# A transformer stack with memory values and several attention variants

A Trainium2 kernel in raw Bass, and a series of changes to it. Each change is traced through the code, then its result is given.

The sync queue streams weight units into four slots of `w_raw`; ScalarE copies them to `w_hi`, VectorE forms the remainder `w_lo`, and PE multiplies with three matmuls per chunk into PSUM banks. Stages take alternate sides of the eight banks: `side[0]` on ScalarE, VectorE and PE chooses between banks 0 to 3 and 4 to 7, and a stair stage also borrows three banks of the old side. RMS statistics go through ScalarE squares, a Pool sum over chunks, a PE matmul with `ones`, and ScalarE's `Ln` and `Exp` into `rstd` or `rstd_mem`. VectorE scales accumulators, forms the low parts of activations whose high parts ScalarE writes, and updates the residual `xT`. All order between engines comes from counted semaphores such as `unit_done`, `h_ready`, `sq_pooled`, `ln_done` and `col_ready`.

## The inputs

The reference program's inputs, by name, type and shape:

~~~text
x: float32 [1, 512, 1024]
mem: float32 [1, 256, 1024]
w_in_a: float32 [1, 1024, 1536]
sink_a: float32 [1, 12]
w_in_b: float32 [1, 1024, 2560]
rpb_b: float32 [1, 12, 15, 31]
t5_table: float32 [32, 12]
w_mem_kv: float32 [2, 1024, 512]
w_out: float32 [2, 1024, 1024]
w_gu: float32 [2, 1024, 5632]
w_down: float32 [2, 2816, 1024]
norm_mix_pre: float32 [2, 1024]
norm_mix_post: float32 [2, 1024]
norm_mem: float32 [2, 1024]
norm_ffn_pre: float32 [2, 1024]
norm_ffn_post: float32 [2, 1024]
norm_mix_g_2: float32 [1, 1024]
w_in_2: float32 [1, 1024, 5888]
b_gate_2: float32 [1, 2048]
w_up_dil_2: float32 [1, 256, 1024]
w_up_sb_2: float32 [1, 512, 1024]
w_out_2: float32 [1, 1024, 1024]
norm_mlp_g_2: float32 [1, 1024]
w_mlp_in_2: float32 [1, 1024, 4096]
w_mlp_out_2: float32 [1, 4096, 1024]
norm_final_g_2: float32 [1024]
~~~

## The kernel

This version passes the check below. Parts that the changes do not touch are left out, as marked.

~~~python
import math
from contextlib import ExitStack
import numpy as np
import concourse.bass as bass
from concourse import mybir
P = 128
D = 1024
S = 512
DC = D // P
HD = 64
MEM = 256
FF = 2816
FC = FF // P
GRID = 64
EPS = 1e-6
NEG = -1e30
BIG = 3e38
N_HEADS = 12
N_SB = 8
G_MIX_PRE, G_MIX_POST, G_MEM, G_FFN_PRE, G_FFN_POST = (16 * n for n in range(5))
G_MIX2, G_MLP2, G_FINAL, G_BIAS = 80, 88, 96, 104
N_GAINS = 120
class Stage:
    def __init__(self, tiles, width=S, stair=False):
        self.tiles, self.width, self.stair = tiles, width, stair
    def after(self, k):
        return self.tiles[k][-1][0] + 1
def program(nc, t, out):
    F32, F32R = mybir.dt.float32, mybir.dt.float32r
    ALU, ACT, AX = mybir.AluOpType, mybir.ActivationFunctionType, mybir.AxisListType
    units = []
    def unit(src, chunks):
        units.append((src, chunks))
        return len(units) - 1
    def tiles_of(w, n, first=0):
        return [[(unit(w[first + i], DC), 0, DC)] for i in range(n)]
    def value_units(w, groups):
        return [[unit(w[g][half], DC) for half in range(2)] for g in range(groups)]
    def split_tiles(w, n, pieces):
        return [[(unit(w[i][:, c:c + m, :], m), c, m) for c, m in pieces] for i in range(n)]
# ... lines 41 to 64 left out
    N_UNITS = len(units)
    with ExitStack() as ctx:
        at = [(nc.sbuf_base + 31) // 32 * 32]
        def place(name, shape, dt=F32, offset=None):
            size = 4 * int(np.prod(shape[1:]))
            if offset is None:
                offset = at[0]
                at[0] += (size + 31) // 32 * 32
            return nc.alloc_sbuf_tensor_at(name, shape, dt, offset=offset)
# ... lines 74 to 83 left out
        K = 1024
# ... lines 85 to 142 left out
        rden = place("rden", [P, 4, 2])
        one_hot = place("one_hot", [32, S], F32, high + 12 * K)
        table = place("table", [32, N_HEADS], F32, high + 14 * K)
        window = place("window", [N_HEADS, S], F32, high + 15 * K)
        toeplitz = place("toeplitz", [N_HEADS, S], F32, high + 17 * K)
        assert at[0] <= nc.sbuf_usable_end, at[0]
        ps = [ctx.enter_context(nc.psum_tensor(f"bank{i}", [P, 512], F32)) for i in range(8)]
        def sem(name):
            return ctx.enter_context(nc.semaphore(name))
        w_loaded = [sem(f"w_loaded{i}") for i in range(4)]
        w_hi_done, w_split, unit_done = sem("w_hi_done"), sem("w_split"), sem("unit_done")
        acc_read_act, merged = sem("acc_read_act"), sem("merged")
        consts_in, mem_in, table_in = sem("consts_in"), sem("mem_in"), sem("table_in")
        x_in = [sem(f"x_in{i}") for i in range(4)]
        consts_set, ones_set = sem("consts_set"), sem("ones_set")
        sq_done, sq_pooled, sq_summed = sem("sq_done"), sem("sq_pooled"), sem("sq_summed")
        ln_done, rstd_done, col_ready, col_read = sem("ln_done"), sem("rstd_done"), sem("col_ready"), sem("col_read")
        h_hi_done, h_ready = sem("h_hi_done"), sem("h_ready")
        x_ready, t_done = sem("x_ready"), sem("t_done")
        acc_read_dve = sem("acc_read_dve")
        act_done, prod_done, a_hi_done, a_ready = sem("act_done"), sem("prod_done"), sem("a_hi_done"), sem("a_ready")
        table_mm, table_set, table_out = sem("table_mm"), sem("table_set"), sem("table_out")
        bias_in = [sem(f"bias_in{i}") for i in range(4)]
        bias_set = sem("bias_set")
        s_ready, s_masked, p_exp = sem("s_ready"), sem("s_masked"), sem("p_exp")
# ... lines 168 to 174 left out
        def slot(tensor, u):
            return tensor[:, u % 4, :units[u][1] * P]
        def stat_count(n):
            return 7 * n
        def bank_of(st, side, k):
            new, old = 4 * (side % 2), 4 * ((side + 1) % 2)
            if not st.stair:
                return ps[new + k % 4]
            return ps[new + k] if k < 4 else ps[old + k - 3] if k < 7 else ps[new + (k - 7) % 4]
        def bank_before(st, k):
            if not st.stair or k >= 11:
                return k - 4
            return k - 7
        class Step:
            def __init__(self, pair, pair_no, qtile, pieces, vs, biased):
                self.pair, self.pair_no, self.qtile, self.pieces, self.vs = pair, pair_no, qtile, pieces, vs
                self.biased = biased
                self.first, self.last = qtile == 0, qtile == 3
                self.width = sum(both[0]["width"] for both in pieces)
        def rows(half):
            return slice(64 * half, 64 * half + 64)
# ... lines 196 to 262 left out
        S_LAG_T, S_LAG_V = 2, 3
        def prob_of(phase, s, half):
            return prob_bufs[phase][2 * (s % 3) + half]
        def pt_of(phase, s, half):
            return pt_bufs[phase][2 * (s % 2) + half]
        STICK = {0: (0, 0, 0), 1: (1, 0, 512), 3: (1, 384, 896), 2: (2, 0, 1024)}
        STICK_BANKS = [(0, 512), (512, 512), (1024, 256)]
        block = ctx.enter_context(nc.Block())
        @block.sync
        def _(sp):
            def load(u):
                src, chunks = units[u]
                if u >= 4:
                    sp.wait_ge(unit_done, u - 3)
                sp.dma_start(slot(w_raw, u), src.rearrange("p c j -> p (c j)")).then_inc(w_loaded[u % 4], 16)
            for part in range(4):
                cs = slice(2 * part, 2 * part + 2)
                sp.dma_start(xT[:, cs, :], t["xT"][:, cs, :]).then_inc(x_in[part], 16)
                if part < 3:
                    load(part)
            sp.dma_start(memT[:, :, :], t["memT"]).then_inc(mem_in, 16)
            for u in range(3, N_UNITS):
                load(u)
            for c in range(DC):
                sp.wait_ge(y_ready, c + 1)
                sp.dma_start(out[:, c, :], y_buf[:, c, :]).then_inc(y_out, 16)
            sp.wait_ge(y_out, 16 * DC)
        @block.gpsimd
        def _(pool):
            nc.gpsimd.memset(ones[:, :], 1.0).then_inc(ones_set, 1)
            nc.gpsimd.memset(raw[:, 1, :P], -1.0).then_inc(consts_set, 1)
            nc.gpsimd.memset(zero_bias[:, :], 0.0).then_inc(consts_set, 1)
            nc.gpsimd.memset(eps[:, :], EPS).then_inc(consts_set, 1)
            def sum_streamed(n):
                pool.wait_ge(sq_summed, n)
                for c in range(DC - 1):
                    pool.wait_ge(sq_done, DC * n + c + 1)
                    if c == 0:
                        made = nc.gpsimd.tensor_copy(sq_sum[:, :], sq[:, 0, :])
                    else:
                        pool.wait_ge(sq_pooled, stat_count(n) + c)
                        made = nc.gpsimd.tensor_tensor(sq_sum[:, :], sq_sum[:, :], sq[:, c % 2, :], ALU.add)
                    made.then_inc(sq_pooled, 1)
            def sum_kept(n, kept, width):
                pool.wait_ge(sq_summed, n)
                for c in range(1, DC):
                    pool.wait_ge(sq_done, DC * n + c + 1)
                    first = kept[:, 0, :] if c == 1 else sq_sum[:, :width]
                    if c > 1:
                        pool.wait_ge(sq_pooled, stat_count(n) + c - 1)
                    nc.gpsimd.tensor_tensor(sq_sum[:, :width], first, kept[:, c, :], ALU.add).then_inc(sq_pooled, 1)
            sum_kept(0, sq_x, S)
            pool.wait_ge(table_set, 1)
            pool.dma_start(t["table_scratch"], toeplitz[:, :].rearrange("h (o s) -> h o s", o=1)
                           .to_broadcast([N_HEADS, P, S])).then_inc(table_out, 16)
            sum_kept(1, sq_mem, MEM)
            pool.wait_ge(table_out, 16)
            pool.wait_ge(consts_in, 96)
            masked = [0]
            loads = [0, 0, 0, 0]
            def biases(phase):
                before = masked[0]
                through = []
                for st in attention[phase]:
# ... lines 327 to 330 left out
                for pair in range(len(through)):
                    if pair >= ring or before:
                        pool.wait_ge(s_masked, through[pair - ring] if pair >= ring else before)
                    for half in range(2):
                        h, slot = 2 * pair + half, 2 * (pair % ring) + half
                        loads[slot] += 1
                        if phase == 0:
                            src = bass.AP(tensor=t["table_scratch"].tensor, offset=P * S * h + 127,
                                          ap=[[S - 1, P], [1, 384]])
                            pool.dma_start(bias_window[:, slot, 1:385], src).then_inc(bias_in[slot], 16)
                            for c in (0, 385):
                                nc.gpsimd.tensor_copy(bias_window[:, slot, c:c + 1],
                                                      sinks[:, h:h + 1]).then_inc(bias_set, 1)
                        elif phase == 1:
                            loads[slot] += 1
# ... lines 346 to 348 left out
                        else:
                            pool.dma_start(bias[:, slot, :], t["alibi"][h]).then_inc(bias_in[slot], 16)
                    if phase == 1:
                        for half in range(2):
                            slot = 2 * (pair % ring) + half
                            pool.wait_ge(bias_in[slot], 16 * loads[slot])
                            view = bias_grid[:, slot, :].rearrange("p (e c) -> p e c", c=GRID)
                            mask = grid_mask[:, :].rearrange("p (o c) -> p o c", o=1).to_broadcast([P, 14, GRID])
                            nc.gpsimd.tensor_tensor(view, view, mask, ALU.add).then_inc(bias_set, 1)
            for layer in range(2):
                biases(layer)
                sum_streamed(2 + 4 * layer)
                pool.wait_ge(h_ready, DC * (4, 6)[layer] - 1)
                sum_kept(3 + 4 * layer, sq_x, S)
                sum_streamed(4 + 4 * layer)
                pool.wait_ge(h_ready, DC * (5, 7)[layer] - 1)
                sum_kept(5 + 4 * layer, sq_x, S)
            biases(2)
            for h in range(N_SB):
                L = prob[:, h % 2, :]
# ... lines 369 to 377 left out
        def _(act):
# ... lines 379 to 389 left out
            def hi_to(u):
                while ahead[0] <= min(u, N_UNITS - 1):
                    v = ahead[0]
                    act.wait_ge(w_loaded[v % 4], 16 * (v // 4 + 1))
                    nc.scalar.copy(slot(w_hi, v), slot(w_raw, v)).then_inc(w_hi_done, 1)
                    ahead[0] += 1
            def dense(st, read=lambda k, acc, done: None, early=0):
                for k in range(len(st.tiles)):
                    for u, _, _ in st.tiles[k]:
                        hi_to(u + 2)
                    if k == len(st.tiles) - 1:
                        hi_to(st.after(k) + 1 + early)
                    read(k, bank_of(st, side[0], k), st.after(k))
                side[0] += 1
            def values(groups, read):
                for g, us in enumerate(groups):
                    for u in us:
                        hi_to(u + 2)
                    act.wait_ge(unit_done, us[-1] + 1)
                    read(g, [ps[4 * (side[0] % 2) + kt] for kt in range(4)])
                    side[0] += 1
            def square_streamed(n, c, src):
                if c >= 2:
                    act.wait_ge(sq_pooled, stat_count(n) + c - 1)
                elif n:
                    act.wait_ge(sq_summed, n)
                nc.scalar.activation(sq[:, c % 2, :], src, ACT.Square).then_inc(sq_done, 1)
            def lead(c, src, dst, gain):
                nc.scalar.activation(dst, src, ACT.Copy, scale=gains[:, gain + c:gain + c + 1]).then_inc(h_hi_done, 1)
            def statistic(n, dst, acc, width=S):
                act.wait_ge(sq_summed, n + 1)
                if n_dve[0]:
                    act.wait_ge(acc_read_dve, n_dve[0])
                if n_x[0]:
                    act.wait_ge(x_ready, n_x[0])
                nc.scalar.activation(dst[:, :width], acc[:, :width], ACT.Ln, bias=eps[:, 0:1],
                                     scale=1.0 / D).then_inc(ln_done, 1)
                act.wait_ge(ln_done, n + 1)
                nc.scalar.activation(dst[:, :width], dst[:, :width], ACT.Exp, scale=-0.5).then_inc(rstd_done, 1)
            def read_f(n, f, at_, gain):
                def read(k, acc, done):
                    act.wait_ge(unit_done, done)
                    square_streamed(n, k, acc[:, :])
                    if k < 4:
                        nc.scalar.activation(f[:, at_ + k, :], acc[:, :], ACT.Copy,
                                             scale=gains[:, gain + k:gain + k + 1]).then_inc(acc_read_act, 1)
                return read
            def leads(n, gain, split):
                for c in range(DC):
                    act.wait_ge(x_ready, n_x[0] - DC + c + 1)
                    lead(c, xT[:, c, :], h_hi[:, c, :], gain)
                    if c < 2:
                        act.wait_ge(sq_summed, n)
                    nc.scalar.activation(sq_x[:, c, :], xT[:, c, :], ACT.Square).then_inc(sq_done, 1)
                    if c == 4:
                        hi_to(split)
            def columns(k_at, dst, n):
                def read(k, acc, done):
                    if k == k_at:
                        cols[0] += 1
                        act.wait_ge(col_ready, cols[0])
                        nc.scalar.activation(dst[:, :n], ps[4 * ((side[0] + 1) % 2)][:, :n], ACT.Copy).then_inc(col_read, 1)
                return read
            cols = [0]
            def logs_and_exps():
                act.preload_act_table_set("natural_log_exp_and_others")
# ... lines 456 to 484 left out
                    if 0 <= d < n and steps[d].last:
                        act.wait_ge(pv_done, pv[0] + d + 1)
                        nc.scalar.copy(o_hi[:, steps[d].pair, :], ps[6 + steps[d].pair_no % 2][:, :]).then_inc(o_hi_done, 1)
                pv[0] += n
            masked, turned, pv = [0], [0], [0]
            act.wait_ge(consts_in, 96)
            act.wait_ge(consts_set, 3)
            logs_and_exps()
            for c in range(DC):
                if c % 2 == 0:
                    act.wait_ge(x_in[c // 2], 16)
                lead(c, xT[:, c, :], h_hi[:, c, :], G_MIX_PRE)
                nc.scalar.activation(sq_x[:, c, :], xT[:, c, :], ACT.Square).then_inc(sq_done, 1)
                if c == 1:
                    hi_to(1)
                if c == 3:
                    hi_to(2)
            hi_to(3)
            statistic(0, rstd, ps[4])
            act.wait_ge(mem_in, 16)
            for c in range(DC):
                lead(c, memT[:, c, :], mh_hi[:, c, :], G_MEM)
                nc.scalar.activation(sq_mem[:, c, :], memT[:, c, :], ACT.Square).then_inc(sq_done, 1)
            def mem_values(layer):
                def read(g, accs):
                    for kt in range(2):
                        nc.scalar.activation(mv[:, layer, kt, :], accs[kt][:, :256], ACT.Copy,
                                             scale=col_mem[:, kt:kt + 1]).then_inc(acc_read_act, 1)
                return read
            def read_values(g, accs):
                for kt in range(4):
                    nc.scalar.activation(v_buf[:, kt, 256 * g:256 * g + 256], accs[kt][:, :256], ACT.Copy,
                                         scale=col[:, kt:kt + 1]).then_inc(acc_read_act, 1)
            def read_gate(k, acc, done):
                p, pair = k // 2 % 2, k // 2
                if k % 2 == 0:
                    act.wait_ge(acc_read_dve, n_dve[0] + k + 1)
                    nc.scalar.activation(act_out[:, p, :], act_out[:, p, :], ACT.Silu).then_inc(act_done, 1)
                else:
                    act.wait_ge(prod_done, n_prod[0] + pair + 1)
                    nc.scalar.copy(a_hi[:, pair, :], raw[:, p, :]).then_inc(a_hi_done, 1)
            for layer in range(2):
                if layer == 0:
                    turned_read = columns(7, col, 4)
                    def read_first(k, acc, done):
                        if k == 5:
                            statistic(1, rstd_mem, ps[4], MEM)
                        if k == 7:
                            act.wait_ge(col_ready, 2)
                        turned_read(k, acc, done)
                        if k == 7:
                            cols[0] += 1
                            nc.scalar.activation(col_mem[:, :], ps[4][:, 8:10], ACT.Copy).then_inc(col_read, 1)
                    dense(proj[0], read_first)
                    n_dve[0] += 6 + 8 + 2
                    dense(mem_k[0])
                    values(mem_v[0], mem_values(0))
                    n_dve[0] += 2
                    for c in range(DC):
                        lead(c, memT[:, c, :], mh_hi[:, c, :], G_MEM + 8)
                else:
                    dense(proj[1], columns(6, col, 4))
                    n_dve[0] += 14
                values(v_in[layer], read_values)
                if layer == 0:
# ... lines 550 to 579 left out
            for s in range(N_SB + 2):
                if s < N_SB:
                    L = prob[:, s % 2, :]
# ... lines 583 to 593 left out
                if 0 <= h < N_SB:
                    A = (prob[:, 2, :], pt1[:, :])[h % 2]
# ... lines 596 to 606 left out
            def read_gates(k, acc, done):
# ... lines 608 to 612 left out
                elif j == 3:
                    act.wait_ge(merged, q + 1)
                    nc.scalar.copy(a_hi[:, q, :], raw[:, 0, :]).then_inc(a_hi_done, 1)
            act.preload_act_table(ACT.Sigmoid)
            dense(gates, read_gates)
            n_dve[0] += 4 * DC
            logs_and_exps()
            def read_x(k, acc, done):
                act.wait_ge(x_ready, n_x[0] + k + 1)
                lead(k, xT[:, k, :], h_hi[:, k, :], G_MLP2)
                square_streamed(10, k, xT[:, k, :])
            dense(w_out2, read_x)
            n_x[0] += DC
            for hf in range(2):
                if hf == 0:
                    statistic(10, rstd, ps[4 * ((side[0] + 1) % 2)])
                def read_squared(k, acc, done):
                    act.wait_ge(prod_done, n_prod[0] + k + 1)
                    nc.scalar.copy(a_hi[:, k, :], raw[:, k % 2, :]).then_inc(a_hi_done, 1)
                dense(mlp_in[hf], read_squared)
                n_prod[0] += 16
                n_dve[0] += 16
                def read_x2(k, acc, done):
                    act.wait_ge(x_ready, n_x[0] + k + 1)
                    square_streamed(11, k, xT[:, k, :])
                if hf == 0:
                    dense(mlp_out[0])
                else:
                    dense(mlp_out[1], read_x2)
                n_x[0] += DC
            statistic(11, rstd, ps[4 * (side[0] % 2)])
        @block.vector
        def _(dve):
            ahead, side = [0], [0]
            n_h, n_prod, n_a, n_dve, n_silu, n_td, n_x = [0], [0], [0], [0], [0], [0], [0]
            def lo_to(u):
                while ahead[0] <= min(u, N_UNITS - 1):
                    v = ahead[0]
                    dve.wait_ge(w_hi_done, v + 1)
                    nc.vector.tensor_tensor(slot(w_lo, v), slot(w_raw, v), slot(w_hi, v).bitcast(F32),
                                            ALU.subtract).then_inc(w_split, 1)
                    ahead[0] += 1
            def dense(st, read=lambda k, acc, done: None, early=0):
                for k in range(len(st.tiles)):
                    for u, _, _ in st.tiles[k]:
                        lo_to(u + 2)
                    if k == len(st.tiles) - 1:
                        lo_to(st.after(k) + 1 + early)
                    read(k, bank_of(st, side[0], k), st.after(k))
                side[0] += 1
            def values(groups):
                for us in groups:
                    for u in us:
                        lo_to(u + 2)
                side[0] += len(groups)
            def trail(c, src, dst_hi, dst_lo, gain):
                dve.wait_ge(h_hi_done, n_h[0] + c + 1)
                nc.vector.scalar_tensor_tensor(dst_lo, src, gains[:, gain + c:gain + c + 1], dst_hi.bitcast(F32),
                                               ALU.mult, ALU.subtract).then_inc(h_ready, 1)
            def add_normed(n, f, at_, f_side, post, pre):
                def scaled(c):
                    if c < 4:
                        return f[:, at_ + c, :]
                    return act_out[:, c % 2, :]
                def scale(c):
                    if c < 4:
                        made = nc.vector.tensor_tensor(scaled(c), scaled(c), rstd[:, :], ALU.mult)
                    else:
                        made = nc.vector.scalar_tensor_tensor(scaled(c), ps[4 * (f_side % 2) + c - 4][:, :],
                                                              gains[:, post + c:post + c + 1], rstd[:, :],
                                                              ALU.mult, ALU.mult)
                    made.then_inc(t_done, 1)
                def add(c):
                    dve.wait_ge(t_done, n_td[0] + c + 1)
                    nc.vector.tensor_tensor(xT[:, c, :], xT[:, c, :], scaled(c), ALU.add).then_inc(x_ready, 1)
                dve.wait_ge(rstd_done, n + 1)
                scale(0)
                add(0)
                for c in range(DC):
                    if c + 1 < DC:
                        scale(c + 1)
                    trail(c, xT[:, c, :], h_hi[:, c, :], h_lo[:, c, :], pre)
                    if c + 1 < DC:
                        add(c + 1)
                n_td[0] += DC
                n_h[0] += DC
            def read_qk(q_tiles, dst):
                def read(k, acc, done):
                    dve.wait_ge(unit_done, done)
                    scale = HD ** -0.5 if k in q_tiles else 1.0
                    nc.vector.scalar_tensor_tensor(dst(k), acc[:, :], scale, rstd[:, :], ALU.mult,
                                                   ALU.mult).then_inc(acc_read_dve, 1)
                return read
            def softmax(phase, o_hi, o_lo):
                steps = attention[phase]
                n = len(steps)
                for s in range(n + S_LAG_V):
# ... lines 710 to 734 left out
                    if 0 <= d < n:
# ... lines 736 to 739 left out
                        if m > 1:
                            nc.vector.tensor_reduce(den[:, i, :], sums[:, i, :, :m], axis=AX.X, op=ALU.add).then_inc(den_done, 1)
                            dens[0] += 1
                            dve.wait_ge(den_done, dens[0])
# ... lines 744 to 747 left out
                        for half in range(2):
                            part = prob_of(phase, d, half)[:, :steps[d].width]
                            nc.vector.tensor_scalar(part, part, rden[:, i, half:half + 1], None, ALU.mult).then_inc(p_ready, 1)
                    d = s - S_LAG_V
                    if 0 <= d < n and steps[d].last:
                        st = steps[d]
                        o_count[0] += 1
                        dve.wait_ge(o_hi_done, o_count[0])
                        nc.vector.tensor_tensor(o_lo[:, st.pair, :], ps[6 + st.pair_no % 2][:, :],
                                                o_hi[:, st.pair, :].bitcast(F32), ALU.subtract).then_inc(o_ready, 1)
                turned[0] += sum(2 * len(x.pieces) for x in steps)
            masked, expd, dens, rdens, o_count, turned = [0], [0], [0], [0], [0], [0]
            def bias_load(phase, pair, half):
                return (2 * (pair % 2) + half, pair // 2 + 1) if phase == 0 else (half, 9 + pair + 1)
            dve.wait_ge(table_mm, 1)
            nc.vector.tensor_tensor(toeplitz[:, :], ps[0][:N_HEADS, :], window[:, :], ALU.add).then_inc(table_set, 1)
            dve.wait_ge(consts_in, 96)
            dve.wait_ge(consts_set, 3)
            for c in range(DC):
                trail(c, xT[:, c, :], h_hi[:, c, :], h_lo[:, c, :], G_MIX_PRE)
                if c == 1:
                    lo_to(1)
                if c == 3:
                    lo_to(2)
            n_h[0] += DC
            lo_to(3)
            for dst, src in ((neg_tri, raw[:, 0, :P]), (unseen, raw[:, 0, P:2 * P]), (neg_ones, raw[:, 1, :P])):
                nc.vector.tensor_copy(dst[:, :], src).then_inc(masks_rounded, 1)
            for c in range(DC):
                trail(c, memT[:, c, :], mh_hi[:, c, :], mh_lo[:, c, :], G_MEM)
            n_h[0] += DC
            def read_proj_a(k, acc, done):
                if k == 0:
                    dve.wait_ge(rstd_done, 1)
                if 6 <= k < 8:
                    dve.wait_ge(unit_done, done)
                    for kv in range(2):
                        for half in range(2):
                            nc.vector.tensor_tensor(k_buf[rows(half), 2 * (k - 6) + kv, :], acc[rows(kv), :],
                                                    rstd[rows(kv), :], ALU.mult).then_inc(acc_read_dve, 1)
                else:
                    read_qk(range(10), lambda k: q_buf[:, k if k < 6 else k - 2, :])(k, acc, done)
            def read_proj_b(k, acc, done):
                if k == 0:
                    dve.wait_ge(rstd_done, 6)
                read_qk((0, 1, 2, 3, 4, 5, 12, 13),
                        lambda k: k_buf[:, k - 6, :] if 6 <= k < 12 else q_buf[:, k if k < 6 else k - 6, :])(k, acc, done)
            def read_mem_k(layer):
                def read(k, acc, done):
                    dve.wait_ge(unit_done, done)
                    dve.wait_ge(rstd_done, 2)
                    nc.vector.tensor_tensor(mk[:, layer, k, :], acc[:, :MEM], rstd_mem[:, :],
                                            ALU.mult).then_inc(acc_read_dve, 1)
                return read
            def read_gate_up(k, acc, done):
                p, pair = k // 2 % 2, k // 2
                dve.wait_ge(unit_done, done)
                if k % 2 == 0:
                    nc.vector.tensor_tensor(act_out[:, p, :], acc[:, :], rstd[:, :], ALU.mult).then_inc(acc_read_dve, 1)
                else:
                    nc.vector.tensor_tensor(raw[:, p, :], acc[:, :], rstd[:, :], ALU.mult).then_inc(acc_read_dve, 1)
                    dve.wait_ge(acc_read_dve, n_dve[0] + k + 1)
                    dve.wait_ge(act_done, n_silu[0] + pair + 1)
                    nc.vector.tensor_tensor(raw[:, p, :], raw[:, p, :], act_out[:, p, :], ALU.mult).then_inc(prod_done, 1)
                    dve.wait_ge(a_hi_done, n_a[0] + pair + 1)
                    nc.vector.tensor_tensor(a_lo[:, pair, :], raw[:, p, :], a_hi[:, pair, :].bitcast(F32),
                                            ALU.subtract).then_inc(a_ready, 1)
            for layer in range(2):
# ... lines 816 to 822 left out
                        trail(c, memT[:, c, :], mh_hi[:, c, :], mh_lo[:, c, :], G_MEM + 8)
                    n_h[0] += DC
                values(v_in[layer])
                if layer == 0:
                    dense(mem_k[1], read_mem_k(1))
                    values(mem_v[1])
                    n_dve[0] += 4
                dve.wait_ge(table_out, 16)
                softmax(layer, h_hi, h_lo)
                n = 2 + 4 * layer
                dense(w_out[layer], early=1)
                add_normed(n, f_in_big, 0, side[0] - 1, G_MIX_POST + 8 * layer, G_FFN_PRE + 8 * layer)
                lo_to(w_out[layer].after(DC - 1) + 3)
                dve.wait_ge(rstd_done, n + 2)
                dense(gate_up[layer], read_gate_up)
                n_dve[0] += 2 * FC
                n_a[0] += FC
                n_prod[0] += FC
                n_silu[0] += FC
                dense(down[layer], early=1)
                add_normed(n + 2, f_in_h, 4, side[0] - 1, G_FFN_POST + 8 * layer, (G_MIX_PRE + 8, G_MIX2)[layer])
                lo_to(down[layer].after(DC - 1) + 3)
            dve.wait_ge(rstd_done, 10)
            dense(proj_dil, read_qk(range(6), lambda k: q_buf[:, k, :] if k < 6 else k2_buf[:, k - 6, :]))
            n_dve[0] += 12
            values(v_dil)
            softmax(2, o2_hi, o2_lo)
            dense(proj_sb, read_qk(range(4), lambda k: q_buf[:, k, :] if k < 4 else k2_buf[:, k - 4, :]))
            n_dve[0] += 8
            values(v_sb)
            nc.vector.tensor_copy(ident_r[:, :], ident[:, :]).then_inc(masks_rounded, 1)
            for s in range(N_SB + 2):
                if s < N_SB:
                    L = prob[:, s % 2, :]
                    for b, (c, w) in enumerate(STICK_BANKS):
                        dve.wait_ge(l_done, 3 * s + b + 1)
                        nc.vector.scalar_tensor_tensor(L[:, c:c + w], ps[3 * (s % 2) + b][:, :w], 0.0,
                                                       L[:, c:c + w], ALU.max, ALU.add).then_inc(l_set, 1)
                    dve.wait_ge(l_masked, 4 * (s + 1))
                    if s:
# ... lines 863 to 873 left out
            def read_gates(k, acc, done):
                q, j = k // 4, k % 4
                dve.wait_ge(unit_done, done)
                if j < 2:
                    nc.vector.tensor_tensor(act_out[:, j, :], acc[:, :], rstd[:, :], ALU.mult).then_inc(acc_read_dve, 1)
                    return
                dve.wait_ge(act_done, n_silu[0] + 2 * q + j - 1)
                nc.vector.tensor_tensor(raw[:, j - 2, :], acc[:, :], act_out[:, j - 2, :], ALU.mult).then_inc(acc_read_dve, 1)
                if j == 3:
                    dve.wait_ge(acc_read_dve, n_dve[0] + k + 1)
                    nc.vector.tensor_tensor(raw[:, 0, :], raw[:, 0, :], raw[:, 1, :], ALU.add).then_inc(merged, 1)
                    dve.wait_ge(a_hi_done, n_a[0] + q + 1)
                    nc.vector.tensor_tensor(a_lo[:, q, :], raw[:, 0, :], a_hi[:, q, :].bitcast(F32),
# ... lines 887 to 890 left out
            def read_x(k, acc, done):
                dve.wait_ge(unit_done, done)
                nc.vector.tensor_tensor(xT[:, k, :], xT[:, k, :], acc[:, :], ALU.add).then_inc(x_ready, 1)
                dve.wait_ge(x_ready, 4 * DC + k + 1)
                trail(k, xT[:, k, :], h_hi[:, k, :], h_lo[:, k, :], G_MLP2)
# ... lines 896 to 907 left out
            def add_x(k, acc, done):
                dve.wait_ge(unit_done, done)
                nc.vector.tensor_tensor(xT[:, k, :], xT[:, k, :], acc[:, :], ALU.add).then_inc(x_ready, 1)
# ... lines 911 to 920 left out
        def _(pe):
# ... lines 922 to 926 left out
            def wait_reads(counts):
                for s, n in zip((acc_read_act, acc_read_dve, x_ready), counts):
                    if n:
                        pe.wait_ge(s, n)
# ... lines 931 to 938 left out
            def end_side(act=0, dve=0, x=0, lent=0):
                borrowed[0] = n_dve[0] + lent if lent else 0
                n_act[0] += act
                n_dve[0] += dve
                n_x[0] += x
                freed.append((n_act[0], n_dve[0], n_x[0]))
                side[0] += 1
# ... lines 946 to 955 left out
            def dense(st, rhs, reads, wait_rhs=lambda chunk: None, hooks={}):
                begin_side()
                seen = 0
                for k, i, c in chunk_order(st):
                    u, first, m = st.tiles[k][i]
                    if i == 0 and c == 0 and bank_before(st, k) >= 0:
                        s, n = reads(bank_before(st, k))
                        pe.wait_ge(s, n)
                    if c == 0:
                        pe.wait_ge(w_split, u + 1)
                    chunk = first + c
                    if k == 0:
                        wait_rhs(chunk)
                    hi, lo = rhs(chunk) if st is not gates or k % 4 < 2 else (o2_hi[:, chunk, :], o2_lo[:, chunk, :])
                    acc = bank_of(st, side[0], k)[:, :st.width]
                    cols = slice(P * c, P * c + P)
                    w1, w2 = w_hi[:, u % 4, cols], w_lo[:, u % 4, cols]
                    start, end = i == 0 and c == 0, i == len(st.tiles[k]) - 1 and c == m - 1
                    mm(acc, w1, hi, start=start, stop=False)
                    mm(acc, w1, lo, start=False, stop=False)
                    last = mm(acc, w2, hi, start=False, stop=end)
                    if c == m - 1:
                        last.then_inc(unit_done, 1)
                    if (k, chunk) in hooks:
                        hooks[k, chunk]()
            def reads_of(sem_, base, counts=None):
                return lambda k: (sem_, base + (k + 1 if counts is None else sum(counts[:k + 1])))
# ... lines 983 to 999 left out
            def add_seven(n, acc):
                def add():
                    if n_norm[0]:
                        pe.wait_ge(ln_done, n_norm[0])
                    pe.wait_ge(sq_pooled, stat_count(n + 1))
                    mm(acc[:, :], ones[:, :], sq_sum[:, :], start=True, stop=False)
                return add
            def add_last(n, acc):
                pe.wait_ge(sq_done, DC * (n + 1))
                mm(acc[:, :], ones[:, :], sq[:, 1, :], start=False, stop=True).then_inc(sq_summed, 1)
                n_norm[0] += 1
            def add_all(n, acc, width=S):
                def add():
                    if n_norm[0]:
                        pe.wait_ge(ln_done, n_norm[0])
                    pe.wait_ge(sq_pooled, stat_count(n + 1))
                    mm(acc[:, :width], ones[:, :], sq_sum[:, :width], start=True, stop=True).then_inc(sq_summed, 1)
                    n_norm[0] += 1
                return add
            def turn_rms(n, src, tiles, acc, first=0):
                def turn():
                    pe.wait_ge(rstd_done, n + 1)
                    for kt in range(tiles):
                        last = mm(acc[:, first + kt:first + kt + 1], src[:, P * kt:P * kt + P], ident[:, 0:1],
                                  start=True, stop=True)
                    last.then_inc(col_ready, 1)
                    n_col[0] += 1
                return turn
            def wait_h(c):
                pe.wait_ge(h_ready, n_h[0] - DC + c + 1)
            def wait_a(n):
                def wait(c):
                    if c >= n - 2:
                        pe.wait_ge(a_ready, n_a[0] - n + c + 1)
                return wait
# ... lines 1035 to 1084 left out
            scored, ready, turned, copied, heads = [0], [0], [0], [0], [0]
            pe.wait_ge(table_in, 48)
            mm(ps[0][:N_HEADS, :], table[:, :], one_hot[:, :], start=True, stop=True).then_inc(table_mm, 1)
            pe.wait_ge(consts_in, 96)
            pe.wait_ge(consts_set, 3)
            pe.wait_ge(ones_set, 1)
            pe.wait_ge(table_set, 1)
            def h(c):
                return h_hi[:, c, :], h_lo[:, c, :]
            def a(c):
                return a_hi[:, c, :], a_lo[:, c, :]
            def mh(c):
                return mh_hi[:, c, :], mh_lo[:, c, :]
            for layer in range(2):
                n = 5 * layer
                old = 4 * ((side[0] + 1) % 2)
                if layer == 0:
                    n_h[0] += DC
                counts = [1] * 6 + [4] * 2 + [1] * 2 if layer == 0 else [1] * 14
                def turn_both():
                    pe.wait_ge(rstd_done, 2)
                    turn_rms(0, rstd, 4, ps[old])()
                    turn_rms(1, rstd_mem, 2, ps[old], 8)()
                hooks = {(3, 3): add_all(n, ps[old]), (6, 3): turn_rms(n, rstd, 4, ps[old])}
                if layer == 0:
                    hooks[5, 3] = add_all(1, ps[old], MEM)
                    hooks[7, 3] = turn_both
                    del hooks[6, 3]
                dense(proj[layer], h, reads_of(acc_read_dve, n_dve[0], counts), wait_h, hooks)
                end_side(dve=sum(counts), lent=sum(counts[:7]))
                if layer == 0:
                    n_h[0] += DC
                    dense(mem_k[0], mh, None, wait_h)
                    end_side(dve=2)
                    values(mem_v[0], mh_hi, mh_lo, 2)
                values(v_in[layer], h_hi, h_lo, 4)
                if layer == 0:
                    n_h[0] += DC
                    dense(mem_k[1], mh, None, wait_h)
                    end_side(dve=2)
                    values(mem_v[1], mh_hi, mh_lo, 2)
                softmax(layer)
                for inner in range(2):
# ... lines 1128 to 1130 left out
                    if inner == 0:
                        def wait_o(c):
                            if c >= DC - 2:
                                pe.wait_ge(o_ready, heads[0] - DC + c + 1)
                        dense(w_out[layer], h, reads_of(acc_read_act, n_act[0]), wait_o,
                              {last: add_seven(n, ps[old + 3])})
                    else:
                        dense(down[layer], a, reads_of(acc_read_act, n_act[0]), wait_a(FC),
                              {last: add_seven(n, ps[old + 3])})
                    end_side(act=4)
# ... lines 1141 to 1144 left out
                    if inner:
                        continue
                    dense(gate_up[layer], h, reads_of(acc_read_dve, n_dve[0]), wait_h, {(3, 3): add_all(n + 1, ps[new])})
                    n_a[0] += FC
                    end_side(dve=2 * FC, lent=7)
# ... lines 1150 to 1161 left out
            for s in range(N_SB + 2):
# ... lines 1163 to 1194 left out
                if e >= 0:
                    A = (prob[:, 2, :], pt1[:, :])[e % 2]
# ... lines 1197 to 1214 left out
            def whole_stat():
                add_seven(10, ps[new])()
                add_last(10, ps[new])
# ... lines 1218 to 1237 left out
def _constants():
# ... lines 1239 to 1253 left out
    return {
        "one_hot": _t5_one_hot(),
        "window": np.tile(window, (12, 1)),
        "grid_mask": np.tile(grid, (2, 1)),
# ... lines 1258 to 1262 left out
def _tiles(w):
    k, n = w.shape
    return np.ascontiguousarray(w.reshape(k // P, P, n // P, P).transpose(2, 1, 0, 3))
def _value_units(w):
    n = w.shape[1]
    return np.ascontiguousarray(w.reshape(2, 4, P, n // 256, 256).transpose(3, 0, 2, 1, 4))
def _chunks(x):
    return np.ascontiguousarray(x.T.reshape(DC, P, -1).transpose(1, 0, 2))
# ... lines 1271 to 1315 left out
def kernel(**inputs):
# ... lines 1317 to 1321 left out
    t = {n: nc.dram_tensor(f"in_{n}", list(a.shape), f32, kind="ExternalInput").ap() for n, a in arrays.items()}
    t["table_scratch"] = nc.dram_tensor("table_scratch", [12, P, 512], f32, kind="Internal").ap()
    out = nc.dram_tensor("out_0", [P, DC, S], f32, kind="ExternalOutput").ap()
# ... lines 1325 to 1329 left out
~~~

## The check

Each version is built for the chip and then run in the instruction-level simulator with its race detector on. The run must end, and the outputs must be finite and agree with the reference within bounds. A version can fail by a data race (a PSUM bank conflict among them), a semaphore race, a deadlock, NaN or inf, wrong values, a read of memory that it has not written, or a refusal by the build. The simulator fills memory that was never written with NaN and refuses most reads of bytes that still belong to an earlier tile.

## Change 1, to the kernel above

This one passes the check and is taken as given; a later change starts from it.

~~~diff
--- before.py
+++ after.py
@@ -494,13 +494,17 @@
                 if c % 2 == 0:
                     act.wait_ge(x_in[c // 2], 16)
                 lead(c, xT[:, c, :], h_hi[:, c, :], G_MIX_PRE)
-                nc.scalar.activation(sq_x[:, c, :], xT[:, c, :], ACT.Square).then_inc(sq_done, 1)
-                if c == 1:
-                    hi_to(1)
+                if c < 3:
+                    hi_to(c)
                 if c == 3:
-                    hi_to(2)
-            hi_to(3)
+                    for early in range(3):
+                        nc.scalar.activation(sq_x[:, early, :], xT[:, early, :], ACT.Square).then_inc(sq_done, 1)
+                if c >= 3:
+                    nc.scalar.activation(sq_x[:, c, :], xT[:, c, :], ACT.Square).then_inc(sq_done, 1)
+            hi_to(6)
+            act.wait_ge(consts_set, 3)
             statistic(0, rstd, ps[4])
+            act.wait_ge(consts_in, 80)
             act.wait_ge(mem_in, 16)
             for c in range(DC):
                 lead(c, memT[:, c, :], mh_hi[:, c, :], G_MEM)
~~~

## Change 2, to the kernel above

~~~diff
--- before.py
+++ after.py
@@ -529,11 +529,10 @@
                     def read_first(k, acc, done):
                         if k == 5:
                             statistic(1, rstd_mem, ps[4], MEM)
-                        if k == 7:
-                            act.wait_ge(col_ready, 2)
                         turned_read(k, acc, done)
                         if k == 7:
                             cols[0] += 1
+                            act.wait_ge(col_ready, cols[0])
                             nc.scalar.activation(col_mem[:, :], ps[4][:, 8:10], ACT.Copy).then_inc(col_read, 1)
                     dense(proj[0], read_first)
                     n_dve[0] += 6 + 8 + 2
@@ -640,7 +639,7 @@
                 else:
                     dense(mlp_out[1], read_x2)
                 n_x[0] += DC
-            statistic(11, rstd, ps[4 * (side[0] % 2)])
+            statistic(11, rstd, ps[4 * ((side[0] + 1) % 2)])
         @block.vector
         def _(dve):
             ahead, side = [0], [0]
@@ -1098,8 +1097,7 @@
             for layer in range(2):
                 n = 5 * layer
                 old = 4 * ((side[0] + 1) % 2)
-                if layer == 0:
-                    n_h[0] += DC
+                n_h[0] += DC
                 counts = [1] * 6 + [4] * 2 + [1] * 2 if layer == 0 else [1] * 14
                 def turn_both():
                     pe.wait_ge(rstd_done, 2)
~~~

The change replaces the early wait for `col_ready` 2 by a wait just before the `col_mem` copy, moves the bank that `statistic(11, ...)` reads to the other side, and adds `DC` to PE's `n_h[0]` in both layers. Two things are to be checked: whether `wait_h` in `proj[1]` asks only for `h_ready` counts already reachable there, and whether `statistic(11, ...)` reads the bank holding its sum.

PE's `wait_h(c)` asks for `h_ready` at `n_h[0] - DC + c + 1`. Before `proj[1]` VectorE's trails number 8 for `xT`, 16 for `memT` and 8 in each of two `add_normed` calls, 40 in all, and the kernel above ends there. The extra `DC` asks for 41 to 48, whose trails stand behind `w_out[1]`, so layer 1 would deadlock. `statistic(11, ...)` would read the first bank of `mlp_out[1]`'s own side, a signed accumulator instead of the sum.

Both faults lie behind one in `proj[0]`. There `turn_both` writes bank 4: four one-column matmuls, the last raising `col_ready` to 1, then two into columns 8 and 9, the last raising it to 2. At `k == 7` `columns` waits for `col_ready` 1 and ScalarE copies `ps[4][:, :4]`. The new wait for 2 comes after this copy, so nothing orders it against the last two matmuls. By the Trainium skill's page "PSUM — Partial Sum Buffer", two engines on one bank and quadrant collide even at disjoint columns. Layer 0 meets this first.

Verdict: it fails with a data race.

Result: the version failed with a data race.

~~~text
PsumBankConflict: PSUM bank conflict (core 0): Activation READ(bank4) and the earlier PE WRITE(bank4) both use PSUM bank 4, partitions 0-31, and nothing orders them: the earlier instruction is PE instruction #189 and engine Activation is only synchronized with PE instructions through #187. Two engines may not access one 2048-byte PSUM bank within the same 32-partition quadrant at the same time, reads included and whether or not their bytes overlap (here partitions 0-127 on PE and 0-127 on Activation): the bank is one single-ported RAM per partition and the hardware does not arbitrate. On trn2 the NEFF runs to completion and NRT reports TRAINIUM_NC_ERROR_TYPE_PSUM_COLLISION (NRT_EXEC_COMPLETED_WITH_ERR, code 1004), a colliding read can return corrupted data and a colliding Activation or DVE write is mostly dropped; measured for every pairing of a PE write, an Activation read or write and a DVE read or write in one block, clean across quadrants and across banks. Order the two with a semaphore wait, or put them on different banks. (neuron-cc's scheduler fences such pairs, in a pass concourse does not run; Tile serializes the accesses to each PSUM bank.)
[cut]
~~~

## Change 3, on top of change 1

~~~diff
--- before.py
+++ after.py
@@ -275,13 +275,27 @@
                 if u >= 4:
                     sp.wait_ge(unit_done, u - 3)
                 sp.dma_start(slot(w_raw, u), src.rearrange("p c j -> p (c j)")).then_inc(w_loaded[u % 4], 16)
-            for part in range(4):
+            def load_x(part):
                 cs = slice(2 * part, 2 * part + 2)
                 sp.dma_start(xT[:, cs, :], t["xT"][:, cs, :]).then_inc(x_in[part], 16)
-                if part < 3:
-                    load(part)
+            load_x(0)
+            load(0)
+            load(1)
+            load_x(1)
+            load(2)
+            load_x(2)
+            load_x(3)
+            load(3)
             sp.dma_start(memT[:, :, :], t["memT"]).then_inc(mem_in, 16)
-            for u in range(3, N_UNITS):
+            sp.dma_start(one_hot[:, :], t["one_hot"]).then_inc(table_in, 16)
+            sp.dma_start(table[:, :], t["t5_table"]).then_inc(table_in, 16)
+            sp.dma_start(window[:, :], t["window"]).then_inc(table_in, 16)
+            sp.dma_start(ident[:, :], t["ident"]).then_inc(consts_in, 16)
+            sp.dma_start(raw[:, 0, :P], t["neg_tri"]).then_inc(consts_in, 16)
+            sp.dma_start(raw[:, 0, P:2 * P], t["unseen"]).then_inc(consts_in, 16)
+            sp.dma_start(grid_mask[:, :], t["grid_mask"]).then_inc(consts_in, 16)
+            sp.dma_start(sinks[:, :], t["sinks"]).then_inc(consts_in, 16)
+            for u in range(4, N_UNITS):
                 load(u)
             for c in range(DC):
                 sp.wait_ge(y_ready, c + 1)
@@ -311,6 +325,7 @@
                     if c > 1:
                         pool.wait_ge(sq_pooled, stat_count(n) + c - 1)
                     nc.gpsimd.tensor_tensor(sq_sum[:, :width], first, kept[:, c, :], ALU.add).then_inc(sq_pooled, 1)
+            pool.wait_ge(h_ready, DC - 1)
             sum_kept(0, sq_x, S)
             pool.wait_ge(table_set, 1)
             pool.dma_start(t["table_scratch"], toeplitz[:, :].rearrange("h (o s) -> h o s", o=1)
@@ -529,14 +544,14 @@
                     nc.scalar.copy(a_hi[:, pair, :], raw[:, p, :]).then_inc(a_hi_done, 1)
             for layer in range(2):
                 if layer == 0:
-                    turned_read = columns(7, col, 4)
+                    turned_read = columns(9, col, 4)
                     def read_first(k, acc, done):
-                        if k == 5:
+                        if k == 8:
                             statistic(1, rstd_mem, ps[4], MEM)
-                        if k == 7:
+                        if k == 9:
                             act.wait_ge(col_ready, 2)
                         turned_read(k, acc, done)
-                        if k == 7:
+                        if k == 9:
                             cols[0] += 1
                             nc.scalar.activation(col_mem[:, :], ps[4][:, 8:10], ACT.Copy).then_inc(col_read, 1)
                     dense(proj[0], read_first)
@@ -763,18 +778,16 @@
             masked, expd, dens, rdens, o_count, turned = [0], [0], [0], [0], [0], [0]
             def bias_load(phase, pair, half):
                 return (2 * (pair % 2) + half, pair // 2 + 1) if phase == 0 else (half, 9 + pair + 1)
-            dve.wait_ge(table_mm, 1)
-            nc.vector.tensor_tensor(toeplitz[:, :], ps[0][:N_HEADS, :], window[:, :], ALU.add).then_inc(table_set, 1)
-            dve.wait_ge(consts_in, 96)
-            dve.wait_ge(consts_set, 3)
             for c in range(DC):
                 trail(c, xT[:, c, :], h_hi[:, c, :], h_lo[:, c, :], G_MIX_PRE)
-                if c == 1:
-                    lo_to(1)
-                if c == 3:
-                    lo_to(2)
+                if c < 3:
+                    lo_to(c)
             n_h[0] += DC
-            lo_to(3)
+            lo_to(6)
+            dve.wait_ge(table_mm, 1)
+            nc.vector.tensor_tensor(toeplitz[:, :], ps[4][:N_HEADS, :], window[:, :], ALU.add).then_inc(table_set, 1)
+            dve.wait_ge(consts_in, 80)
+            dve.wait_ge(consts_set, 3)
             for dst, src in ((neg_tri, raw[:, 0, :P]), (unseen, raw[:, 0, P:2 * P]), (neg_ones, raw[:, 1, :P])):
                 nc.vector.tensor_copy(dst[:, :], src).then_inc(masks_rounded, 1)
             for c in range(DC):
@@ -836,7 +849,7 @@
                 n = 2 + 4 * layer
                 dense(w_out[layer], early=1)
                 add_normed(n, f_in_big, 0, side[0] - 1, G_MIX_POST + 8 * layer, G_FFN_PRE + 8 * layer)
-                lo_to(w_out[layer].after(DC - 1) + 3)
+                lo_to(w_out[layer].after(DC - 1) + 6)
                 dve.wait_ge(rstd_done, n + 2)
                 dense(gate_up[layer], read_gate_up)
                 n_dve[0] += 2 * FC
@@ -845,7 +858,7 @@
                 n_silu[0] += FC
                 dense(down[layer], early=1)
                 add_normed(n + 2, f_in_h, 4, side[0] - 1, G_FFN_POST + 8 * layer, (G_MIX_PRE + 8, G_MIX2)[layer])
-                lo_to(down[layer].after(DC - 1) + 3)
+                lo_to(down[layer].after(DC - 1) + 6)
             dve.wait_ge(rstd_done, 10)
             dense(proj_dil, read_qk(range(6), lambda k: q_buf[:, k, :] if k < 6 else k2_buf[:, k - 6, :]))
             n_dve[0] += 12
~~~

The change reorders the sync queue's first loads, issues table and constant loads there, moves VectorE's `toeplitz` add after `lo_to(6)` with `ps[4]` as source, and shifts several waits, lookaheads and read points. Two things are to be checked: whether `lo_to(6)` can finish before VectorE raises `table_set`, given PE's waits, and whether `ps[4]` holds the table product when `toeplitz` is formed.

VectorE's `lo_to(6)` now precedes the `toeplitz` add that raises `table_set`. Splitting unit 4 needs `w_hi_done` 5, ScalarE's copy needs `load(4)`, and SP holds `load(4)` for `unit_done` 1. PE raises `unit_done` only behind `pe.wait_ge(table_set, 1)`. That circle is a deadlock.

PE's table matmul still writes `ps[0][:N_HEADS, :]`, so `ps[4]` does not hold the table product. This is a further fault.

Both come after a fault in the loads. PE waits for `table_in` 48, three transfers of 16, and then reads `one_hot`. The version it starts from meets that wait although its sync block never raises `table_in`, so another queue already loads `one_hot`, and the diff removes no load. SP now writes `one_hot` too, with no wait on `table_in`. The Trainium skill's page "DMA: Bandwidth & Descriptors" lets only a waited completion semaphore order two DMAs, so the two writes race. Everything SP issues ahead of this transfer waits for nothing, so the race is met before any engine's stall ends the run.

Verdict: it fails with a data race.

Result: the version failed with a data race.

~~~text
RaceCondition: Single-core race (core 0)
WRITE(one_hot_105) without proper synchronization with prior op WRITE(one_hot_105) that updates table_in to 16, but this WRITE only waited on table_in >= 0. Both are SDMA packets (numbered per (queue, engine) ring, over the whole run, in the order their producers registered them): prior is packets on HWDGE queue of Activation (qActDynamicHW) engines 0,1,2,3,4,5,6,7,8,9,10,11,12,13,14,15 (#0 on engine 0); current is packets on HWDGE queue of SP (qSPDynamicHW) engines 0,1,2,3,4,5,6,7,8,9,10,11,12,13,14,15 (#9 on engine 0): different DMA queues, and nothing but a waited semaphore orders packets a [cut]
[cut]
~~~

## Change 4, to the kernel above

~~~diff
--- before.py
+++ after.py
@@ -1010,8 +1010,6 @@
                 n_norm[0] += 1
             def add_all(n, acc, width=S):
                 def add():
-                    if n_norm[0]:
-                        pe.wait_ge(ln_done, n_norm[0])
                     pe.wait_ge(sq_pooled, stat_count(n + 1))
                     mm(acc[:, :width], ones[:, :], sq_sum[:, :width], start=True, stop=True).then_inc(sq_summed, 1)
                     n_norm[0] += 1
~~~

The change removes from `add_all` the PE wait for `ln_done` that came before its matmul into the statistic bank. Two things are to be checked: whether the remaining `sq_pooled` wait orders each such matmul after the ScalarE `Ln` read of the previous sum in that bank, and whether `n_norm[0]` still gives `add_seven` the right `ln_done` count.

`add_all(n, ...)` still waits for `sq_pooled` at `stat_count(n + 1)`, which is 7(n + 1). The last of these counts is Pool's final add in `sum_kept(n, ...)`, issued after `sq_done` reaches 8n + 8, all squares of statistic n. For n = 1 ScalarE issues the `sq_mem` squares after `statistic(0, rstd, ps[4])`, which itself waits for `ln_done` 1 before its `Exp`. So `sq_pooled` 14 implies that the `Ln` has finished reading bank 4.

For later `sq_x` statistics `leads` waits for `x_ready` before each square. VectorE raises it in `add_normed(n - 1, ...)` only after `rstd_done` n, and that `Exp` follows ScalarE's wait for `ln_done` n. Every earlier `Ln` is therefore complete. For n = 0 `n_norm[0]` was 0, and no wait was issued before either.

The line `n_norm[0] += 1` stays in `add_all` and in `add_last`, once for each sum, and each sum has one `Ln`. `add_seven(2, ...)` thus waits for `ln_done` 2, the reads of statistics 0 and 1.

Verdict: it passes the check.

Result: the version passed the check.
